# A change to a kernel

A Trainium2 kernel in raw Bass. Each change is traced through the code before it is run; then its result is given, and at the end why.

## The inputs

From the reference program:

~~~python
D_MODEL = 1024
BATCH = 1
SEQ = 1024
DEPTH = 1
N_MIXERS = 2
POOL_EXPAND = 2
D_POOL = POOL_EXPAND * D_MODEL
POOL_WINDOWS = (2, 4, 8, 16)
N_POOL_GROUPS = len(POOL_WINDOWS)
POOL_GROUP = D_POOL // N_POOL_GROUPS
HEAD_DIM = 64
N_HEADS = D_MODEL // HEAD_DIM
N_KV = 4
HPG = N_HEADS // N_KV
D_ATT = N_HEADS * HEAD_DIM
D_KV = N_KV * HEAD_DIM
N_BRANCH = 3
CMP_BLOCK = 32
CMP_STRIDE = 16
CMP_HIDDEN = 4 * HEAD_DIM
SEL_BLOCK = 64
SEL_TOPN = 8
WINDOW = 256
Q_BLOCK = 64
NSA_SPLITS = (D_ATT, D_KV, D_KV, D_KV, D_KV, D_KV, D_KV, D_ATT, N_BRANCH * N_HEADS)
NSA_VALUE_SLOTS = (2, 4, 6)
D_NSA_IN = sum(NSA_SPLITS)
N_POOL_LAYERS = (DEPTH + N_MIXERS - 1) // N_MIXERS
N_NSA_LAYERS = DEPTH // N_MIXERS
DN_ALPHA = (2.0 * DEPTH) ** 0.25
DN_BETA = (8.0 * DEPTH) ** -0.25
LN_EPS = 1e-5
NEG_INF = -1e30
FORCE_SCORE = 1e9
DEPTH_2 = 2
GRID_W = 64
CTX_LEN = 256
N_HEADS_2 = D_MODEL // HEAD_DIM
A_KV_HEADS = 4
A_GROUPS = N_HEADS_2 // A_KV_HEADS
A_WINDOW = 128
A_BLOCK = 128
def setup_inputs(seed=0):
    out = dict(first_inputs(seed))
    for name, value in second_inputs(seed + 1).items():
        if name != "x":
            out[name + "_2"] = value
    return out
def setup_inputs(seed=0):
    import zlib
    import numpy as np
    out = dict(_drawn_inputs(seed))
    spreads = {}
    factors = {'ln_b': 2.734,
     'pool_scale': 79.561,
     'b_ada_2': 8.0,
     'a_sink_2': 44.691,
     'b_rel_bias_2': 4.474,
     'ctx_2': 2.864}
    for name, (base, spread) in spreads.items():
        noise = np.random.default_rng([zlib.crc32(name.encode()), seed]).standard_normal(out[name].shape)
        drawn = base * np.exp(spread * noise) if base else spread * noise
        out[name] = __import__('jax').numpy.asarray(drawn.astype(out[name].dtype))
    for name, factor in factors.items():
        out[name] = (out[name] * factor).astype(out[name].dtype)
    return out
~~~

## The kernel

This version passes the check below. Parts that the changes do not touch are left out, as marked.

~~~python
from collections import namedtuple
from contextlib import ExitStack
import numpy as np
import concourse.bass as bass
from concourse import mybir
F32 = mybir.dt.float32
F32R = mybir.dt.float32r
ALU = mybir.AluOpType
ACT = mybir.ActivationFunctionType
P = 128
D = 1024
S = 1024
C = 256
TC = S + C
KT = D // P
HALF = 512
UNIT = KT * P
HD = 64
HEADS = 16
PAIRS = HEADS // 2
Q_SCALE = HD ** -0.5
# ... lines 22 to 24 left out
MASKED = -1e30
NO_MAX = 3e38
SLOTS = 4
GROUPS = 4
WINDOWS = (2, 4, 8, 16)
PAD = 16
W_SLOTS = 3
# ... lines 32 to 37 left out
A_UNIT = GROUPS * L1_UNITS + 4
AO_UNIT = A_UNIT + 20
B_UNIT = AO_UNIT + OUT_UNITS[0]
BO_UNIT = B_UNIT + 4 * PAIRS
# ... lines 42 to 48 left out
LAT_CHUNKS = [(0, HALF), (HALF, HALF)]
ALL_CHUNKS = LAT_CHUNKS + [(S, C)]
MOD_ORDER = ((2, 0, 1), (0, 2, 1))
MODS = tuple([(ch, k) for ch in order for k in range(KT)] for order in MOD_ORDER)
MOD_SLOTS = 4
ROW_SLOTS = 2
OUT_SLOTS = 4
LN_TILES = (list(range(8)), [0, 1, 2, 3, 8, 9, 4, 5, 6, 7], list(range(8)))
# ... lines 57 to 78 stand in the diff
B_PLAN = [[(kind, 0) for kind in "qkvgt"]] + [[(kind, j) for kind in "vqkg"] for j in range(1, PAIRS)]
PLANS = (A_PLAN, B_PLAN)
# ... lines 81 to 91 stand in the diff
        for kind, pair in stage:
            if kind == "t":
                row += [Chunk(0, kind, pair, n, None, t0, tn, 0, tn) for n, (t0, tn) in enumerate(turns)]
            else:
                spans = LAT_CHUNKS if layer == 1 and kind in "qg" else ALL_CHUNKS
# ... lines 97 to 100 left out
        row.sort(key=lambda c: (c.kind, c.pair, c.n) == ("g", PAIRS - 1, 1))
        stages.append([c._replace(index=index + n) for n, c in enumerate(row)])
        index += len(row)
    return stages, index
def out_chunks(layer, unit, index):
    early, first = ((0, 2), (0, 1))[layer], ((0, 2), (0,))[layer]
# ... lines 107 to 114 left out
A_CHUNK = GROUPS * L1_CHUNKS
A_STAGES, AO_CHUNK = lay_out(0, A_UNIT, A_CHUNK)
AO_CHUNKS = out_chunks(0, AO_UNIT, AO_CHUNK)
B_CHUNK = AO_CHUNK + len(AO_CHUNKS)
B_STAGES, BO_CHUNK = lay_out(1, B_UNIT, B_CHUNK)
# ... lines 120 to 137 left out
HI_COUNT = {c.index: n + 1 for n, c in enumerate(c for row in B_STAGES for c in row if c.kind in "qk")}
# ... lines 139 to 164 left out
        part = cut[min(parts - 1, int((past + t / 2) / total * parts))]
# ... lines 166 to 181 left out
Y_FIRST = (((0, HALF), (S, C)), ((0, HALF),))
# ... lines 183 to 188 left out
    for n, part in enumerate(parts):
# ... lines 190 to 197 left out
        self.eng, self.sem, self.base = eng, sem, 0
# ... lines 199 to 202 left out
def build(nc, a):
    ctx = ExitStack()
    sems = {}
    def sem(name):
        sems[name] = ctx.enter_context(nc.semaphore(name))
        return sems[name]
    base = (nc.sbuf_base + 63) // 64 * 64
    at = [base]
    limit = nc.sbuf_usable_end
    def sb(name, shape, dt=F32, offset=None):
        size = 4 * int(np.prod(shape[1:]))
        size = (size + 31) // 32 * 32
        where = at[0] if offset is None else offset
        assert where + size <= limit, (name, where + size - limit)
        if offset is None:
            at[0] += size
        return nc.alloc_sbuf_tensor_at(name, shape, dt, offset=where)
    w_hi = sb("w_hi", [P, W_SLOTS, UNIT], F32R)
    w_lo_at = at[0]
    w_lo = sb("w_lo", [P, W_SLOTS, UNIT], F32R)
# ... lines 223 to 230 left out
    sink_neg = sb("sink_neg", [P, HEADS])
    corr = sb("corr", [P, GROUPS, PAD])
# ... lines 233 to 236 left out
    var_eps = sb("var_eps", [P, ROW_SLOTS])
    minus_half = sb("minus_half", [P, 1])
# ... lines 239 to 246 stand in the diff
    act_buf = sb("act_buf", [P, KT, TC])
    region = at[0]
# ... lines 249 to 263 left out
    at[0] = region
    u_hi = sb("u_hi", [P, KT, TC], F32R)
    u_lo_at = at[0]
    u_lo = sb("u_lo", [P, KT, TC], F32R)
# ... lines 268 to 274 left out
    at[0] = act_at
    a_y = [sb(f"a_y{n}", [P, TC]) for n in range(2)]
    prob_t = sb("prob_t", [P, 2, 2, KEY_TILES, P])
    logits = [sb(f"logits{n}", [P, KEYS + 2]) for n in range(SLOTS)]
    shared_end = at[0]
    av = [None, sb("a_v1", [P, TC // P, P])]
# ... lines 281 to 288 stand in the diff
        return [sb(f"{name}_{part}", [P, length], F32R, offset=where) for part, where in zip(("hi", "lo"), places)]
    def both(name, length, at0, at1):
        return [pair_of(f"{name}{n}", length, where, where + 4 * length) for n, where in enumerate((at0, at1))]
    aq = both("aq", TC, after_u, after_u + 8 * TC)
    at[0] = after_u + 16 * TC
# ... lines 294 to 298 left out
    a_raw["v", 0] = sb("a_raw_v0", [P, TC], offset=ak_at + 8 * TC)
    a_raw.update((("q", m), raw_q) for m in range(PAIRS))
    at[0] = ak_at + 16 * TC
    av[0] = sb("a_v0", [P, TC // P, P])
# ... lines 303 to 317 stand in the diff
    pj = [bank(6), bank(7)]
    ps_first = [bank(4), bank(5)]
    ps_score = [bank(0, 2), bank(2, 2)]
    ps_pt = [bank(4), bank(5)]
    ps_out = bank(3)[:, HALF - P:HALF]
# ... lines 323 to 334 left out
    pj_done, pj_free = sem("pj_done"), [sem("pj_free0"), sem("pj_free1")]
    const_loaded, ctx_loaded = sem("const_loaded"), sem("ctx_loaded")
# ... lines 337 to 342 left out
    par_ready = sem("par_ready")
    mod_done, mod_split = sem("mod_done"), sem("mod_split")
    res_ready, res_stored = sem("res_ready"), sem("res_stored")
    res_loaded = [sem("res_loaded0"), sem("res_loaded1")]
    early_loaded = sem("early_loaded")
    rope_loaded, mask_loaded, rows_loaded = sem("rope_loaded"), sem("mask_loaded"), sem("rows_loaded")
    rope_turned, rope_scaled = sem("rope_turned"), sem("rope_scaled")
    rope_added, rows_hi = sem("rope_added"), sem("rows_hi")
    q_split, k_split, b_hi_done = sem("q_split"), sem("k_split"), sem("b_hi_done")
    tab_loaded, bias_ready = sem("tab_loaded"), sem("bias_ready")
    score_done, logit_done, prob_done = sem("score_done"), sem("logit_done"), sem("prob_done")
    rec_done, prob_scaled = sem("rec_done"), sem("prob_scaled")
    pt_done, pt_act, pt_dve = sem("pt_done"), sem("pt_act"), sem("pt_dve")
    pv_done, gate_tanh, gated = sem("pv_done"), sem("gate_tanh"), sem("gated")
    y_stored, y_loaded = sem("y_stored"), [sem(f"y_loaded{k}") for k in range(STAGED)]
    y_more, y_late_hi, y_late = [sem(f"y_more{k}") for k in range(STAGED)], sem("y_late_hi"), sem("y_late")
    y_hi_done, y_split, y_split_pool = sem("y_hi_done"), sem("y_split"), sem("y_split_pool")
    out_scaled, out_ready, last_ready = sem("out_scaled"), sem("out_ready"), sem("last_ready")
    out_stored = [sem(f"out_stored{s}") for s in range(OUT_SLOTS)]
    dve_step, pool_step = sem("dve_step"), sem("pool_step")
# ... lines 363 to 372 left out
    def col(t, n, lo=None, hi=None):
        lo, hi = lo or 0, hi or t.shape[2]
        return t[:, bass.ds(n, 1), lo:hi].rearrange("p a n -> p (a n)")
    def from_halves(ap):
# ... lines 377 to 383 stand in the diff
        if t == 0:
            return P, [(P, 0, 2 * P), ctx], [0, 1, 8, 9], P
# ... lines 386 to 395 stand in the diff
        return slice(n * turns, (n + 1) * turns) if there else None
    def out_bank(layer, g):
        aside = 0 <= g - (TILE0[layer] + (PAIRS - 1) * TILES[layer] - 1) < 3
        return (pj[EARLY[layer][0].index % 2][:, 0:P], True) if aside else (ps_out, False)
    def score_column(layer, t, c):
        return P + c - (first_key(layer, t) if layer == 0 and t >= S // P else 0)
    def key_tiles(layer, t):
        return (KEYS - first_key(layer, t)) // P
    def steps_of(layer, g):
        pair, t = divmod(g - TILE0[layer], TILES[layer])
        return pair, t, 2 * g
# ... lines 407 to 422 stand in the diff
            if n >= W_SLOTS:
                sp.wait_ge(pj_done, UNIT_END[n - W_SLOTS])
            if n - W_SLOTS in LAST_END:
                sp.wait_ge(last_done, LAST_END[n - W_SLOTS])
            slot = n % W_SLOTS
            sp.dma_start(w_raw[:, slot, :], a["weights"][UNIT_SRC[n]]).then_inc(w_loaded[slot], 16)
        def load_ada(n):
            after(sp, ada_done, n)
            sp.dma_start(w_ada[:, :], a["w_ada"][n]).then_inc(ada_loaded, 16)
# ... lines 432 to 436 left out
        for g in range(GROUPS):
            for u in range(L1_UNITS + (4 if g == GROUPS - 1 else 0)):
# ... lines 439 to 443 left out
                if g == GROUPS - 1 and u == 9:
                    sp.wait_ge(g_split, 8 * GROUPS)
                    sp.dma_start(act_buf[:, :, S:TC], a["ctx_t"]).then_inc(ctx_loaded, 16)
        for dst, src in ((rope_cos, "rope_cos"), (rope_sin, "rope_sin")):
            sp.dma_start(dst[:, :], a[src]).then_inc(rope_loaded, 16)
        load_unit(A_UNIT + 2)
        def store_residual(layer, n):
            t0, tn = ALL_CHUNKS[MOD_ORDER[layer][n]] if layer == 0 else LAT_CHUNKS[n]
            sp.wait_ge(res_ready, KT * (3 * layer + n + 1))
            sp.dma_start(residual[layer][:, :, t0:t0 + tn].rearrange("k p n -> p k n"), act_buf[:, :, t0:t0 + tn]).then_inc(res_stored, 16)
        def store_y(layer, pair):
            sp.wait_ge(gated, TILE0[layer] + (pair + 1) * TILES[layer])
            buf = y_buf[layer][pair % 2]
            sp.dma_start(staged[layer][pair], buf[:, :]).then_inc(y_stored, 16)
        def load_y(layer, loaded, spans, chunks):
            sp.wait_ge(pj_done, chunks)
            sp.wait_ge(y_stored, 16 * STAGED * (layer + 1))
            for k in range(STAGED):
                for t0, tn in spans:
                    sp.dma_start(y_all[:, k, t0:t0 + tn], staged[layer][k, :, t0:t0 + tn]).then_inc(loaded[k], 16)
        def load_early(layer):
            sp.wait_ge(logit_done, STEP0[layer] + 2 * (PAIRS - 1) * TILES[layer])
            for o in range(2):
                sp.dma_start(early[layer][:, o, :], residual[layer][o]).then_inc(early_loaded, 16)
        def load_res(layer, i):
            for c in RES[layer][i]:
                sp.dma_start(res[:, i % 2, c.t0:c.t0 + c.tn], residual[layer][c.pair, :, c.t0:c.t0 + c.tn]).then_inc(
                    res_loaded[i % 2], 16)
        def store_out(i):
            sp.wait_ge(out_ready, i + 1)
            sp.dma_start(a["out"][i], out_tile[:, i % OUT_SLOTS, :]).then_inc(out_stored[i % OUT_SLOTS], 16)
        def store_last():
            i = S // P - 1
            for h in range(2):
                half = slice(h * HALF, (h + 1) * HALF)
# ... lines 479 to 503 left out
        sp.dma_start(a_mask[:, :], a["a_mask"]).then_inc(mask_loaded, 16)
# ... lines 505 to 512 left out
        load_y(0, y_loaded, Y_FIRST[0], AO_CHUNK - 1)
        load_early(0)
        load_unit(AO_UNIT + 2)
# ... lines 516 to 521 stand in the diff
        store_residual(1, 1)
        for n in range(B_UNIT + 1, B_UNIT + 4):
            load_unit(n + W_SLOTS)
        for j in range(PAIRS - 1):
# ... lines 526 to 528 left out
            sp.wait_ge(bias_ready, (j + 1) * (2 * B_BUILDS))
            for h in range(2):
                load_tab(sp, j + 1, h)
            load_unit(n + 2)
            if j < STAGED:
                load_unit(n + 3)
                store_y(1, j)
        load_y(1, y_loaded, Y_FIRST[1], BO_CHUNK - 1)
        load_early(1)
        load_unit(BO_UNIT + 2)
        load_y(1, y_more, LAT_CHUNKS[1:], BO_CHUNK)
        load_out(1)
        for i in range(3, S // P - 1):
            store_out(i)
        store_last()
        for s in range(OUT_SLOTS):
            sp.wait_ge(out_stored[s], 16 * (S // P // OUT_SLOTS + (s == OUT_SLOTS - 1)))
        sp.wait_ge(res_stored, 16 * 5)
        sp.wait_ge(y_stored, 16 * 2 * STAGED)
    @block.gpsimd
    def _(pool):
        step = Chain(pool, pool_step)
        def split(n):
            slot = n % W_SLOTS
            pool.wait_ge(w_loaded[slot], 16 * (n // W_SLOTS + 1))
            pool.tensor_copy(w_hi[:, slot, :], w_raw[:, slot, :]).then_inc(w_hi_done, 1)
            pool.wait_ge(w_hi_done, n + 1)
            pool.tensor_tensor(w_lo[:, slot, :], w_raw[:, slot, :], w_hi[:, slot, :].bitcast(F32),
                               ALU.subtract).then_inc(w_split, 1)
# ... lines 558 to 591 left out
        def rope(kind, pair):
            n, raw = ROPES.index((kind, pair)), a_raw[kind, pair]
            pool.wait_ge(rope_turned, n + 1)
            pool.tensor_tensor(a_swap[:, :], a_swap[:, :], rope_sin[:, :], ALU.mult).then_inc(rope_scaled, 1)
            if pair:
                pool.tensor_tensor(raw[:, 0:S], raw[:, 0:S], rope_cos[:, :], ALU.mult).then_inc(rope_scaled, 1)
        def split_y(layer, *pairs):
            for k in pairs:
                if k < STAGED:
                    pool.wait_ge(y_loaded[k], Y_LOADS[layer])
                else:
                    pool.wait_ge(gated, TILE0[layer] + (k + 1) * TILES[layer])
                    pool.wait_ge(pj_done, (AO_CHUNK, BO_CHUNK)[layer] - 1)
                src = y_all[:, k, :] if k < STAGED else y_buf[layer][k % 2]
                for t0, tn in Y_FIRST[layer]:
                    ins = pool.tensor_copy(u_hi[:, k, t0:t0 + tn], src[:, t0:t0 + tn])
                ins.then_inc(y_hi_done, 1)
        def split_late(layer, *pairs):
            for k in pairs:
                if k < STAGED:
                    pool.wait_ge(y_more[k], 16 * (layer + 1))
                else:
                    pool.wait_ge(pj_done, (AO_CHUNK, BO_CHUNK)[layer])
                src = y_all[:, k, HALF:S] if k < STAGED else y_buf[layer][k % 2][:, HALF:S]
                pool.tensor_copy(u_hi[:, k, HALF:S], src).then_inc(y_late_hi, 1)
                pool.wait_ge(y_late_hi, (KT - 1) * layer + k + 1)
                pool.tensor_tensor(u_lo[:, k, HALF:S], src, u_hi[:, k, HALF:S].bitcast(F32), ALU.subtract).then_inc(y_late, 1)
# ... lines 619 to 629 left out
        for k in POOL_LOW[0]:
            pool.wait_ge(y_hi_done, k + 1)
            for t0, tn in Y_FIRST[0]:
                ins = pool.tensor_tensor(u_lo[:, k, t0:t0 + tn], y_all[:, k, t0:t0 + tn], u_hi[:, k, t0:t0 + tn].bitcast(F32),
# ... lines 634 to 638 left out
        pool.memset(bias[:, :, :, LAT_KEYS:KEYS], 0.0).then_inc(pool_step, 1)
# ... lines 640 to 642 left out
        for i in range(6):
            root(1, i)
            split(AO_UNIT + KT + W_SLOTS + i)
        root(1, 6)
        root(1, 7)
        split(B_UNIT + 2)
        root(1, 8)
# ... lines 650 to 702 stand in the diff
            pool.tensor_tensor(out, out, b_row[:, :], ALU.add).then_inc(out_ready, 1)
        for n in range(BO_UNIT + W_SLOTS, BO_UNIT + KT + W_SLOTS):
            split(n)
# ... lines 706 to 715 left out
    def _(pe):
        def product(out, w, x, first, last):
            (wh, wl), (xh, xl) = w, x
            pe.matmul(out, wh, xh, start=first, stop=False)
            pe.matmul(out, wh, xl, start=False, stop=False)
            return pe.matmul(out, wl, xh, start=False, stop=last)
# ... lines 722 to 738 left out
        def dense(c, unit, w0, xs, kts, h, low=None):
# ... lines 740 to 791 left out
        def work(layer, part):
            for c, lo, hi in part:
                out = pj[c.index % 2]
                if lo == 0:
                    after(pe, pj_free[c.index % 2], c.index // 2)
                    if c.unit is not None:
                        pe.wait_ge(w_split, c.unit + 1)
                if c.kind == "t":
                    rows = a_raw["v", c.pair] if layer == 0 else b_vt
                    if lo == 0:
                        for v in CHUNKS[layer]["v", c.pair]:
                            consumed(pe, v)
                    for t in range(c.t0 + lo, c.t0 + hi):
                        mm = pe.transpose(out[:, (t - c.t0) * P:(t - c.t0 + 1) * P], rows[:, t * P:(t + 1) * P], ident[:, :])
                else:
                    slot = c.unit % W_SLOTS
# ... lines 808 to 815 stand in the diff
            pair, t, s = steps_of(layer, g)
            if s:
                pe.wait_ge(logit_done, s)
            if t == 0 and layer == 0:
                pe.wait_ge(q_split, pair + 1)
                pe.wait_ge(k_split, pair // 4 + 1)
            elif t == 0:
# ... lines 823 to 840 stand in the diff
        def turn_probs(layer, g, h):
# ... lines 842 to 847 left out
            c0 = first_key(layer, t)
# ... lines 849 to 853 left out
            tiles = turned_values(layer, pair, t, h)
            if tiles is not None:
                rows = b_vt if layer == 1 else a_raw["v", 1]
                for v in CHUNKS[layer]["v", pair + 1 if layer == 1 else 1]:
                    consumed(pe, v)
                for c, tile in enumerate(range(tiles.start, tiles.stop)):
                    for n in range(2):
                        r = slice(n * HD, (n + 1) * HD)
                        at = (key_tiles(layer, t) + c) * HD
                        tr = pe.transpose(ps_pt[n][:, at:at + HD], rows[r, tile * P:(tile + 1) * P], ident[r, r])
            tr.then_inc(pt_done, 1)
        def outputs(layer, g):
# ... lines 866 to 871 left out
            if not aside and (layer == 1 or (t + 2) % TILES[0] < S // P):
                pe.wait_ge(logit_done, min(s + 6, STEP0[layer] + 2 * PAIRS * TILES[layer]))
            elif t == TILES[layer] - 1:
                after(pe, pj_free[EARLY[layer][0].index % 2], EARLY[layer][0].index // 2)
# ... lines 876 to 885 stand in the diff
                    mm = pe.matmul(out[r, :], v[:, tile, r], prob_t[:, g % 2, h, c, :], start=c == 0,
                                   stop=c == len(tiles) - 1)
            mm.then_inc(pv_done, 1)
        def project(layer, row, n, lo=0, hi=KT):
# ... lines 890 to 945 left out
        def attention(layer):
            first, end = TILE0[layer], TILE0[layer] + PAIRS * TILES[layer]
            for g in range(first, end):
# ... lines 949 to 952 left out
                if pair == PAIRS - 1:
                    if t == 3:
                        pe.wait_ge(gated, g - 1)
                    for part in PARTS[layer][pair][t]:
                        if part[0].kind == "g":
                            work(layer, [part])
                            continue
                        if part[0].n == 1:
                            pe.wait_ge(y_late, (KT - 1) * layer + part[2])
                            work(layer, [part])
                            continue
                        below = [k for k in POOL_LOW[layer] if k < part[2]]
                        pe.wait_ge(y_split, LOW_COUNT[0] * layer + part[2] - len(below))
# ... lines 966 to 1022 left out
            to_rows(2, i)
# ... lines 1024 to 1030 stand in the diff
            act.dma_start(dst, src).then_inc(const_loaded, 16)
        def wait_chunk(c):
            act.wait_ge(pj_done, c + 1)
        for s in pj_free:
            act.wait_ge(x_loaded[0], 16).then_inc(s, 2)
        for k in range(KT):
            act.wait_ge(x_loaded[k], 16)
            act.activation(x_hi[:, k, :], act_buf[:, k, 0:S], ACT.Copy).then_inc(x_hi_done, 1)
        act.wait_ge(const_loaded, 16 * len(loads))
# ... lines 1040 to 1082 left out
        def normalise(n, scaled):
# ... lines 1084 to 1087 left out
            act.activation(by_halves(x_hat[:, n % 2, :]), from_halves(ps_rows[s]), ACT.Identity, scale=rstd[:, s:s + 1],
                           bias=neg_mean[:, s:s + 1]).then_inc(ln_norm, 1)
        def take(layer, c):
            span, src = slice(c.t0, c.t0 + c.tn), pj[c.index % 2][:, 0:c.tn]
            if c.kind in "tpo":
                return
# ... lines 1094 to 1104 stand in the diff
                elif c.n == 0 and c.kind in "kv" and c.pair:
                    act.wait_ge(k_split, c.pair + (c.kind == "v"))
                raw = a_raw[c.kind, c.pair]
# ... lines 1108 to 1130 stand in the diff
            s += h
            act.wait_ge(logit_done, s + 1)
            c0, end, n, lg = first_key(layer, t), KEYS + 1 - layer, s % SLOTS, logits[s % SLOTS]
            act.activation(lg[:, c0:end], lg[:, c0 + 1:end + 1], ACT.Exp, scale=-1.0,
                           bias=neg_max[:, n:n + 1], accum_out=row_sum[:, n:n + 1]).then_inc(prob_done, 1)
        def divide(layer, g, h):
# ... lines 1137 to 1140 left out
            act.activation(pr, pr, ACT.Copy, scale=row_rec[:, n:n + 1]).then_inc(prob_scaled, 1)
# ... lines 1142 to 1261 left out
    def _(dve):
        step = Chain(dve, dve_step)
        def wait_chunk(c):
            dve.wait_ge(pj_done, c + 1)
        start_at_one(dve, x_loaded[0], 16, (ada_done, u_used))
# ... lines 1267 to 1273 stand in the diff
            for h in range(2):
                if g == 0 and i == 1:
# ... lines 1276 to 1279 left out
            src, lo, sh = u, 0, 1
            for n in range(g + 1):
                dst = win[n % 2]
                lo += sh
                step(dve.tensor_tensor(dst[:, lo:PAD + S], src[:, lo:PAD + S], src[:, lo - sh:PAD + S - sh], ALU.add))
                src, sh = dst, 2 * sh
# ... lines 1286 to 1447 left out
        def take(layer, c):
            span, src, free = slice(c.t0, c.t0 + c.tn), pj[c.index % 2][:, 0:c.tn], pj_free[c.index % 2]
            if c.kind == "p":
                residual_sum(layer, c)
            elif c.kind == "t":
                dve.wait_ge(pj_done, c.index + 1)
                v = av[c.pair] if layer == 0 else bv[c.pair % 2]
                dve.tensor_copy(v[:, c.t0:c.t0 + c.tn, :], pj[c.index % 2][:, 0:c.tn * P].rearrange(
# ... lines 1456 to 1472 stand in the diff
            n, c0 = s % SLOTS, first_key(layer, t)
# ... lines 1474 to 1490 stand in the diff
            n = s % SLOTS
            dve.reciprocal(row_rec[:, n:n + 1], row_sum[:, n:n + 1]).then_inc(rec_done, 1)
        def take_probs(layer, g, h):
# ... lines 1494 to 1498 left out
            tiles = turned_values(layer, pair, t, h)
# ... lines 1500 to 1504 left out
        def gate_output(layer, g):
            pair, t, _ = steps_of(layer, g)
            consumed(dve, CHUNKS[layer]["g", pair][t // 4])
# ... lines 1508 to 1514 stand in the diff
            src = y_all[:, k, :] if k < STAGED else y_buf[layer][k % 2]
            for t0, tn in Y_FIRST[layer] if k < KT - 1 else y_spans(layer)[n:n + 1]:
                ins = dve.tensor_tensor(u_lo[:, k, t0:t0 + tn], src[:, t0:t0 + tn], u_hi[:, k, t0:t0 + tn].bitcast(F32), ALU.subtract)
            ins.then_inc(y_split, 1)
# ... lines 1519 to 1662 left out
    units, span = [], np.arange(P)
# ... lines 1664 to 1670 left out
    for kind, n in (part for stage in A_PLAN for part in stage):
# ... lines 1672 to 1678 left out
    for kind, j in (part for stage in B_PLAN for part in stage):
# ... lines 1680 to 1687 left out
def turned(x):
    return x.T.reshape(KT, P, -1).transpose(1, 0, 2)
def by_feature(v):
    return v.reshape(-1, P).T
def shape_tables():
    t = {"ident": np.eye(P)}
# ... lines 1694 to 1711 stand in the diff
    a_mask[:, 0], a_mask[:, 2], a_mask[:, 5] = before, behind, before
    a_mask = a_mask.reshape(P, 9 * P)
    t["a_mask"] = a_mask
    freq = np.float32(10000.0) ** (-(p % 16).astype(np.float32) / np.float32(16))
    tok = np.arange(S)
# ... lines 1717 to 1721 left out
def kernel(**inputs):
# ... lines 1723 to 1725 left out
    arrays = shape_tables()
# ... lines 1727 to 1729 left out
    arrays["x_t"], arrays["ctx_t"] = turned(x["x"][0]), turned(x["ctx_2"][0])
    arrays["c_rows"] = np.stack([x["c_2"][0], x["c_ctx_2"]])
    arrays["vecs"] = np.concatenate([by_feature(x[n]) for n in ("ln_g", "ln_b")]
                                    + [by_feature(x[n][0]) for n in ("ln_g_2", "ln_b_2")]
# ... lines 1734 to 1742 stand in the diff
    aps["out"] = nc.dram_tensor("out", (S // P, P, D), F32, kind="ExternalOutput").ap()
    build(nc, aps)
    r = run_bass_kernel_spmd(nc, [{n + "_in": v for n, v in arrays.items()}], core_ids=[0])
    return r.results[0]["out"].reshape(1, S, D)
~~~

## The check

Each version is built for the chip and then run in the instruction-level simulator with its race detector on. The run must end, and the outputs must be finite and agree with the reference within bounds. A version can fail by a data race, a semaphore race, a deadlock, NaN or inf, wrong values, a read of memory that it has not written, or a refusal by the build. The simulator fills memory that was never written with NaN and refuses most reads of bytes that still belong to an earlier tile.

## Change 1, to the kernel above

~~~diff
--- before.py
+++ after.py
@@ -57,22 +57,21 @@
 LN0 = (0, 8, 18)
 GRID = 64
 ROWS = S // GRID
-KEY_COL = (0, 8, 24, 32)
-COL_TYPE = (0, 1, 1, 2)
-KEY_ROWS, KEY_COLS = 12, 32
-LAT_KEYS = KEY_ROWS * KEY_COLS
+BAND = P // ROWS
+LAT_KEYS = 3 * P
 KEYS = LAT_KEYS + C
 KEY_TILES = KEYS // P
-TAB_R, TAB_C = 23, 63
-TAB_RUN = TAB_R * TAB_C - (7 * TAB_C + 15)
-TAB_ROWS = 16
-B_BUILDS = 6
-LAST_BIAS_USE = ((1, 6), (1, 7), (0, 0), (0, 2), (0, 3), (0, 4))
+TAB = 2 * ROWS - 1
+TAB_RUN = (ROWS - 1) * TAB + ROWS + BAND
+BIAS_FIRST = (0, -1, -1)
+MASK_AT = (0, 2 * P, 5 * P)
+B_BUILDS = 3
+LAST_BIAS_USE = (0, 6, 7)
 TILES = (S // P + C // P, S // P)
 TILE0 = (0, PAIRS * TILES[0])
 STEP0 = tuple(2 * t for t in TILE0)
 B_STEPS = 2 * TILES[1]
-V_TILE, V_TURNS, V_TILES = (0, 3), (2, 3), (S // P + C // P, 18)
+V_TILE, V_TURNS, V_TILES = (0, 3), (2, 2), (S // P + C // P, S // P + C // P)
 STAGED = PAIRS - 2
 A_PLAN = [[("k", 0), ("q", 0), ("v", 0), ("g", 0), ("t", 0)], [("q", 1), ("g", 1)], [("q", 2), ("k", 1), ("g", 2)],
           [("q", 3), ("v", 1), ("g", 3)]] + [[("q", j), ("g", j)] for j in range(4, PAIRS)]
@@ -81,11 +80,11 @@
 ROPES = [part for stage in A_PLAN for part in stage if part[0] in "qk"]
 A_START = [("k", 2), ("q", 2), ("k", 0), ("v", 2), ("q", 0), ("v", 0), ("k", 1), ("q", 1), ("v", 1)] + [("g", n) for n in range(3)] + [("t", n) for n in range(3)]
 B_START = [("q", 0), ("k", 0), ("v", 0), ("k", 2), ("v", 2), ("q", 1), ("k", 1), ("v", 1), ("g", 0), ("g", 1)]
-B_START += [("t", n) for n in range(5)]
+B_START += [("t", n) for n in range(3)]
 STARTS = (A_START, B_START)
 Chunk = namedtuple("Chunk", "index kind pair n unit t0 tn k0 steps")
 def lay_out(layer, unit, index):
-    turns = ([(0, 4), (4, 4), (8, 2)], [(0, 4), (4, 4), (8, 4), (12, 4), (16, 2)])[layer]
+    turns = [(0, 4), (4, 4), (8, 2)]
     stages = []
     for stage in PLANS[layer]:
         row = []
@@ -239,8 +238,6 @@
     neg_max = sb("neg_max", [P, SLOTS])
     row_sum = sb("row_sum", [P, SLOTS])
     row_rec = sb("row_rec", [P, SLOTS])
-    row_mask = sb("row_mask", [P, 2, KEY_ROWS])
-    col_mask = sb("col_mask", [P, 3, KEY_COLS])
     ada_at = at[0]
     w_ada = sb("w_ada", [P, UNIT])
     act_at = at[0]
@@ -281,8 +278,8 @@
     a_mask = sb("a_mask", [P, 9 * P])
     assert at[0] <= region
     b_y = [sb(f"b_y{n}", [P, S], offset=act_at + n * 4 * S) for n in range(2)]
-    bv = [None, sb("b_v1", [P, 18, P], offset=shared_end)]
-    assert shared_end + 4 * 18 * P <= region
+    bv = [None, sb("b_v1", [P, TC // P, P], offset=shared_end)]
+    assert shared_end + 4 * TC <= region
     y_buf = (a_y, b_y)
     y_all = sb("y_all", [P, KT, TC], offset=u_lo_at)
     def pair_of(name, length, *places):
@@ -303,15 +300,16 @@
     rope_cos = sb("rope_cos", [P, S])
     rope_sin = sb("rope_sin", [P, S])
     bk1_at, bq1_at, bv0_at = after_u, after_u + 8 * TC, after_u + 8 * (TC + S)
-    bv[0] = sb("b_v0", [P, 18, P], offset=bv0_at)
+    bv[0] = sb("b_v0", [P, TC // P, P], offset=bv0_at)
     bk0_at = bv0_at + 4 * 18 * P
     bk = both("bk", TC, bk0_at, bk1_at)
     bq = both("bq", S, bk0_at + 8 * TC, bq1_at)
     at[0] = bk0_at + 8 * (TC + S)
     early = (sb("early0", [P, 2, TC], offset=after_u), sb("early1", [P, 2, S], offset=bk0_at))
-    b_vt = sb("b_vt", [P, 18 * P])
-    bias = sb("bias", [P, 2, 2, KEYS])
-    tab = [sb("tab0", [P, TAB_ROWS * TAB_C], offset=ada_at), sb("tab1", [P, TAB_ROWS * TAB_C])]
+    b_vt = sb("b_vt", [P, TC])
+    bias = sb("bias", [P, 2, B_BUILDS, KEYS])
+    tab = [sb(f"tab{h}", [P, ROWS, TAB], offset=ada_at + 4 * h * ROWS * TAB) for h in range(2)]
+    b_mask = sb("b_mask", [P, 7 * P])
     psum = ctx.enter_context(nc.psum_tensor("psum", [P, 8 * HALF], F32))
     def bank(n, count=1):
         return psum[:, n * HALF:(n + count) * HALF]
@@ -377,7 +375,7 @@
         return ap.rearrange("p (h k n) -> p k h n", h=2, n=HD)
     def by_halves(ap):
         return ap.rearrange("p (k h n) -> p k h n", h=2, n=HD)
-    def a_tile(t):
+    def key_span(t):
         latent, ctx = KEYS - C, (KEYS - C, S, C)
         if t >= S // P:
             return latent, [ctx], [8, 9], 3 * P
@@ -386,10 +384,14 @@
         if t == S // P - 1:
             return P, [(P, (t - 1) * P, 2 * P), ctx], [t - 1, t, 8, 9], 5 * P
         return 0, [(0, (t - 1) * P, 3 * P), ctx], [t - 1, t, t + 1, 8, 9], 0
-    def b_window(rows, half, cb):
-        return rows.rearrange("p (r c) -> p r c", c=GRID)[:, 4 * half:4 * half + KEY_ROWS, KEY_COL[cb]:KEY_COL[cb] + KEY_COLS]
+    def in_bands(rows, n):
+        return rows[:, 0:S].rearrange("p (b r c) -> p r b c", c=BAND, r=ROWS)[:, n * ROWS // 2:(n + 1) * ROWS // 2]
+    def by_rows(ap):
+        return ap.rearrange("p (r b c) -> p r b c", b=S // P, c=BAND)
+    def half_columns(rows, n):
+        return rows[:, 0:S].rearrange("p (r c) -> p r c", c=GRID)[:, :, n * GRID // 2:(n + 1) * GRID // 2]
     def first_key(layer, t):
-        return a_tile(t)[0] if layer == 0 else 0
+        return key_span(t)[0]
     def turned_values(layer, pair, t, h):
         n, turns = 2 * (t - V_TILE[layer]) + h, V_TURNS[layer]
         there = (pair < PAIRS - 1 if layer == 1 else pair == 3) and 0 <= n < V_TILES[layer] // turns
@@ -407,16 +409,15 @@
     def y_tile(layer, buf, t):
         if layer == 0:
             return buf[:, t * P:(t + 1) * P]
-        half, cb = t // 4, t % 4
-        return buf[:, half * HALF:(half + 1) * HALF].rearrange("p (r c) -> p r c", c=GRID)[:, :, cb * 16:(cb + 1) * 16]
+        return buf[:, :].rearrange("p (r c) -> p r c", c=GRID)[:, :, t * BAND:(t + 1) * BAND]
     def y_spans(layer):
         return ((ALL_CHUNKS[0], ALL_CHUNKS[2], ALL_CHUNKS[1]), LAT_CHUNKS)[layer]
     def mod_count(layer, ch):
         return len(MODS[0]) * layer + KT * (MOD_ORDER[layer].index(ch) + 1)
     def load_tab(sp, j, h):
         table = a["bias_tab"][bass.ds(2 * j + h, 1)]
-        runs = bass.AP(tensor=table.tensor, offset=table.offset, ap=[[TAB_C, 8], [1, 16], [1, TAB_RUN]])
-        sp.dma_start(tab[h][:, 0:TAB_RUN], runs).then_inc(tab_loaded, 16)
+        runs = bass.AP(tensor=table.tensor, offset=table.offset, ap=[[TAB, ROWS], [1, BAND], [1, TAB_RUN]])
+        sp.dma_start(tab[h].rearrange("p r c -> p (r c)")[:, 0:TAB_RUN], runs).then_inc(tab_loaded, 16)
     @block.sync
     def _(sp):
         def load_unit(n):
@@ -516,6 +517,7 @@
         load_y(0, y_more, LAT_CHUNKS[1:], AO_CHUNK)
         for h in range(2):
             load_tab(sp, 0, h)
+        sp.dma_start(b_mask[:, :], a["b_mask"]).then_inc(mask_loaded, 16)
         load_out(0)
         store_residual(1, 0)
         load_unit(B_UNIT + W_SLOTS)
@@ -650,53 +652,46 @@
         root(1, 9)
         residuals(1, 0)
         def bias_tile(j, b):
-            half, kind, slot = b // 3, b % 3, b % 2
-            d = -4 * half
-            e = -8 * kind
-            r0, c0 = 11 - d, 31 - e
+            lo = 0 if b == 1 else P
             for h in range(2):
-                back, tile = LAST_BIAS_USE[b]
-                pool.wait_ge(logit_done, (j - back) * B_STEPS + (STEP0[1] + 2 * tile + h + 1))
-                src = tab[h][:, :].rearrange("p (r c) -> p r c", c=TAB_C)
-                src = src[:, r0 - KEY_ROWS + 1:r0 + 1, c0 - KEY_COLS + 1:c0 + 1][:, ::-1, ::-1]
-                dst = bias[:, h, slot, 0:LAT_KEYS].rearrange("p (r c) -> p r c", c=KEY_COLS)
-                cm = col_mask[:, kind, :].rearrange("p (a c) -> p a c", a=1).to_broadcast([P, KEY_ROWS, KEY_COLS])
-                rm = row_mask[:, half, :].rearrange("p (r a) -> p r a", a=1).to_broadcast([P, KEY_ROWS, KEY_COLS])
-                step(pool.tensor_tensor(dst, src, cm, ALU.add))
-                pool.tensor_tensor(dst, dst, rm, ALU.add).then_inc(bias_ready, 1)
+                if j:
+                    pool.wait_ge(logit_done, STEP0[1] + (j - 1) * B_STEPS + 2 * LAST_BIAS_USE[b] + h + 1)
+                dst = bias[:, h, b, lo:LAT_KEYS].rearrange("p (g r c) -> p g r c", r=ROWS, c=BAND)
+                mask = b_mask[:, MASK_AT[b]:MASK_AT[b] + LAT_KEYS - lo].rearrange("p (g r c) -> p g r c", r=ROWS, c=BAND)
+                for g in range((LAT_KEYS - lo) // P):
+                    at = (1 - BIAS_FIRST[b] - g) * BAND
+                    ins = pool.tensor_tensor(dst[:, g], tab[h][:, :, at:at + BAND][:, ::-1, ::-1], mask[:, g], ALU.add)
+                ins.then_inc(bias_ready, 1)
         def first_bias(j):
             pool.wait_ge(tab_loaded, (j + 1) * 32)
-            for b in range(2):
+            for h in range(2):
+                flat = tab[h].rearrange("p r c -> p (r c)")[:, 0:TAB_RUN]
+                step(pool.tensor_scalar(flat, flat, 1.0 / Q_SCALE, None, ALU.mult))
+            for b in range(1 if j else B_BUILDS):
                 bias_tile(j, b)
+        pool.wait_ge(mask_loaded, 32)
         first_bias(0)
         residuals(1, 1)
         for n in range(B_UNIT, B_UNIT + 4):
             split(n + W_SLOTS)
         for j in range(PAIRS):
             n, more = B_UNIT + 4 * (j + 1), j + 1 < PAIRS
-            bias_tile(j, 2)
+            if j:
+                bias_tile(j, 1)
             if more:
                 split(n + W_SLOTS)
-            if not more:
-                split_y(1, 0, 1)
-            bias_tile(j, 3)
-            if not more:
-                split_y(1, 2, 3, 4)
-            bias_tile(j, 4)
+            if j:
+                bias_tile(j, 2)
             if more:
                 split(n + 1 + W_SLOTS)
-            else:
-                split_y(1, 5, 6)
-                split_late(1, 0, 1, 2, 3)
-            bias_tile(j, 5)
-            if not more:
-                split_late(1, 4, 5, 6)
-                split(BO_UNIT + 2)
-            if more:
                 first_bias(j + 1)
                 split(n + 2 + W_SLOTS)
                 if j + 2 < PAIRS:
                     split(n + 3 + W_SLOTS)
+            else:
+                split_y(1, *range(KT - 1))
+                split_late(1, *range(KT - 1))
+                split(BO_UNIT + 2)
         def add_row(t):
             pool.wait_ge(out_scaled, t + 1)
             out = out_tile[:, t % OUT_SLOTS, :]
@@ -808,8 +803,11 @@
                     for n in range(lo, hi):
                         k = c.k0 + n
                         w = slice(k * P, (k + 1) * P)
-                        mm = product(out[:, 0:c.tn], (w_hi[:, slot, w], w_lo[:, slot, w]),
-                                     (u_hi[:, k, c.t0:c.t0 + c.tn], u_lo[:, k, c.t0:c.t0 + c.tn]), n == 0, n == c.steps - 1)
+                        if layer == 1 and c.kind == "g":
+                            xs = half_columns(u_hi[:, k, :], c.n), half_columns(u_lo[:, k, :], c.n)
+                        else:
+                            xs = u_hi[:, k, c.t0:c.t0 + c.tn], u_lo[:, k, c.t0:c.t0 + c.tn]
+                        mm = product(out[:, 0:c.tn], (w_hi[:, slot, w], w_lo[:, slot, w]), xs, n == 0, n == c.steps - 1)
                 if hi == c.steps:
                     mm.then_inc(pj_done, 1)
         def scores(layer, g):
@@ -823,18 +821,14 @@
                 for c in CHUNKS[1]["q", pair] + CHUNKS[1]["k", pair]:
                     consumed(pe, c)
             (qh, ql), (kh, kl) = (aq[pair % 2], ak[pair // 4]) if layer == 0 else (bq[pair % 2], bk[pair % 2])
-            if layer == 0:
-                spans = [(c, n, lambda k, k0=k0, n=n: k[:, k0:k0 + n]) for c, k0, n in a_tile(t)[1]]
-            else:
-                spans = [(0, LAT_KEYS, lambda k: b_window(k[:, 0:S], t // 4, t % 4)), (LAT_KEYS, C, lambda k: k[:, S:TC])]
-            for c, n, keys in spans:
+            for c, k0, n in key_span(t)[1]:
                 at = score_column(layer, t, c)
                 for m, (q, k) in enumerate(((qh, kh), (qh, kl), (ql, kh))):
                     for h in range(2):
                         r = slice(h * HD, (h + 1) * HD)
                         if m == 0 and h == 1 and at + n > HALF and g >= 3 and not out_bank(layer, g - 3)[1]:
                             pe.wait_ge(gated, g - 2)
-                        mm = pe.matmul(ps_score[h][:, at:at + n], q[r, t * P:(t + 1) * P], keys(k[r, :]),
+                        mm = pe.matmul(ps_score[h][:, at:at + n], q[r, t * P:(t + 1) * P], k[r, k0:k0 + n],
                                        start=m == 0, stop=m == 2)
                         if m == 2 and c == KEYS - C:
                             mm.then_inc(score_done, 1)
@@ -876,10 +870,7 @@
             if t == 0 and pair == 0:
                 for c in CHUNKS[layer]["t", 0]:
                     consumed(pe, c)
-            if layer == 0:
-                v, tiles = av[pair // 4], a_tile(t)[2]
-            else:
-                v, tiles = bv[pair % 2], [t % 4 * 4 + t // 4 + n for n in range(3)] + [16, 17]
+            v, tiles = (av[pair // 4], bv[pair % 2])[layer], key_span(t)[2]
             for c, tile in enumerate(tiles):
                 for h in range(2):
                     r = slice(h * HD, (h + 1) * HD)
@@ -1024,7 +1015,7 @@
     @block.scalar
     def _(act):
         loads = [(ident[:, :], a["ident"]), (vecs[:, :], a["vecs"]),
-                 (corr[:, :, :], a["corr"]), (row_mask[:, :, :], a["row_mask"]), (col_mask[:, :, :], a["col_mask"]),
+                 (corr[:, :, :], a["corr"]),
                  (sink_neg[:, :], bass.AP(tensor=a["sink"].tensor, offset=0, ap=[[0, P], [1, HEADS]])),
                  (c_in[:, :, :], bass.AP(tensor=a["c_rows"].tensor, offset=0, ap=[[0, P], [D, 2], [1, D]]))]
         for dst, src in loads:
@@ -1094,11 +1085,15 @@
             act.wait_ge(pj_done, c.index + 1)
             if c.kind == "g":
                 y = y_buf[layer][c.pair % 2]
+                if layer == 1:
+                    out, src = half_columns(y, c.n), src.rearrange("p (r c) -> p r c", c=GRID // 2)
+                else:
+                    out = y[:, span]
                 if c.n == 0 and c.pair >= 2:
                     act.wait_ge(y_stored, 16 * (STAGED * layer + c.pair - 1))
                 elif c.n == 0 and c.pair == 0:
                     act.wait_ge(res_stored, 16 * (3 + 2 * layer))
-                act.activation(y[:, span], src, ACT.Tanh, scale=0.5).then_inc(gate_tanh, 1)
+                act.activation(out, src, ACT.Tanh, scale=0.5).then_inc(gate_tanh, 1)
             elif layer == 0:
                 if c.n == 0 and c.kind == "q" and c.pair:
                     act.wait_ge(q_split, c.pair)
@@ -1108,23 +1103,23 @@
                 act.activation(raw[:, span], src, ACT.Copy, scale=Q_SCALE if c.kind == "q" else 1.0).then_inc(
                     pj_free[c.index % 2], 1)
             elif c.kind == "q":
-                hi = bq[c.pair % 2][0]
-                act.activation(hi[:, span].rearrange("p (b r c) -> p b r c", b=4, r=8),
-                               src.rearrange("p (r b c) -> p b r c", b=4, r=8), ACT.Copy).then_inc(b_hi_done, 1)
+                act.activation(in_bands(bq[c.pair % 2][0], c.n), by_rows(src), ACT.Copy).then_inc(b_hi_done, 1)
             elif c.kind == "k":
-                act.activation(bk[c.pair % 2][0][:, span], src, ACT.Copy, scale=Q_SCALE).then_inc(b_hi_done, 1)
+                hi = bk[c.pair % 2][0]
+                if c.n < 2:
+                    ins = act.activation(in_bands(hi, c.n), by_rows(src), ACT.Copy)
+                else:
+                    ins = act.activation(hi[:, span], src, ACT.Copy)
+                ins.then_inc(b_hi_done, 1)
             else:
                 if c.n == 0 and c.pair == 1:
                     act.wait_ge(pj_done, CHUNKS[1]["t", 0][-1].index + 1)
                 elif c.n == 0 and c.pair:
                     act.wait_ge(pt_done, STEP0[1] + 2 * ((c.pair - 2) * TILES[1] + V_TILE[1]) + V_TILES[1] // V_TURNS[1])
                 if c.n < 2:
-                    for cb in range(4):
-                        dst = b_vt[:, cb * HALF + c.n * C:cb * HALF + (c.n + 1) * C].rearrange("p (r c) -> p r c", c=KEY_COLS)
-                        ins = act.activation(dst, src.rearrange("p (r c) -> p r c", c=GRID)[
-                            :, :, KEY_COL[cb]:KEY_COL[cb] + KEY_COLS], ACT.Copy)
+                    ins = act.activation(in_bands(b_vt, c.n), by_rows(src), ACT.Copy)
                 else:
-                    ins = act.activation(b_vt[:, 16 * P:18 * P], src, ACT.Copy)
+                    ins = act.activation(b_vt[:, span], src, ACT.Copy)
                 ins.then_inc(pj_free[c.index % 2], 1)
         def probs(layer, g, h):
             pair, t, s = steps_of(layer, g)
@@ -1267,7 +1262,7 @@
         for k in range(KT):
             dve.wait_ge(x_hi_done, k + 1)
             dve.tensor_tensor(x_lo[:, k, :], act_buf[:, k, 0:S], x_hi[:, k, :].bitcast(F32), ALU.subtract).then_inc(x_split, 1)
-        dve.wait_ge(const_loaded, 16 * 7)
+        dve.wait_ge(const_loaded, 16 * 5)
         step(dve.tensor_scalar(sink_neg[:, :], sink_neg[:, :], -1.0, None, ALU.mult))
         def window(g, i):
             w = WINDOWS[g]
@@ -1456,17 +1451,20 @@
                     "p (t n) -> p t n", n=P)).then_inc(free, 1)
             elif c.kind == "g":
                 dve.wait_ge(gate_tanh, GATE_COUNT[c.index])
-                y = y_buf[layer][c.pair % 2][:, span]
+                y = y_buf[layer][c.pair % 2]
+                if layer == 1:
+                    y, src = half_columns(y, c.n), src.rearrange("p (r c) -> p r c", c=GRID // 2)
+                else:
+                    y = y[:, span]
                 dve.scalar_tensor_tensor(y, y, 1.0, src, ALU.add, ALU.mult).then_inc(free, 1)
-            elif layer == 1 and c.kind == "q":
+            elif layer == 1 and c.kind in "qk":
                 dve.wait_ge(b_hi_done, HI_COUNT[c.index])
-                hi, lo = (x[:, span].rearrange("p (b r c) -> p b r c", b=4, r=8) for x in bq[c.pair % 2])
-                dve.tensor_tensor(lo, src.rearrange("p (r b c) -> p b r c", b=4, r=8), hi.bitcast(F32),
-                                  ALU.subtract).then_inc(free, 1)
-            elif layer == 1 and c.kind == "k":
-                dve.wait_ge(b_hi_done, HI_COUNT[c.index])
-                hi, lo = (x[:, span] for x in bk[c.pair % 2])
-                dve.scalar_tensor_tensor(lo, src, Q_SCALE, hi.bitcast(F32), ALU.mult, ALU.subtract).then_inc(free, 1)
+                hi, lo = (bq if c.kind == "q" else bk)[c.pair % 2]
+                if c.n < 2:
+                    hi, lo, src = in_bands(hi, c.n), in_bands(lo, c.n), by_rows(src)
+                else:
+                    hi, lo = hi[:, span], lo[:, span]
+                dve.tensor_tensor(lo, src, hi.bitcast(F32), ALU.subtract).then_inc(free, 1)
         def logit(layer, g, h):
             pair, t, s = steps_of(layer, g)
             s += h
@@ -1474,17 +1472,17 @@
             if s >= SLOTS:
                 dve.wait_ge(pt_done, s - SLOTS + 1)
             if layer == 0:
-                start, m0 = sink_neg[:, 2 * pair + h:2 * pair + h + 1], a_tile(t)[3]
+                start, m0 = sink_neg[:, 2 * pair + h:2 * pair + h + 1], key_span(t)[3]
                 add = a_mask[:, m0:m0 + KEYS - c0]
                 if t < 2:
                     step(dve.tensor_copy(logits[n][:, KEYS + 1:KEYS + 2], start))
             else:
-                b = 3 * (t // 4) + COL_TYPE[t % 4]
-                start, add = NO_MAX, bias[:, h, b % 2, :]
+                b = 0 if t == 0 else 2 if t == TILES[1] - 1 else 1
+                start, add = NO_MAX, bias[:, h, b, c0:KEYS]
                 dve.wait_ge(bias_ready, pair * (2 * B_BUILDS) + (2 * b + h + 1))
             dve.wait_ge(score_done, s + 1)
-            dve.tensor_tensor_reduce(logits[n][:, c0 + 1:KEYS + 1], ps_score[h][:, score_column(layer, t, c0):score_column(layer, t, KEYS)], add, -1.0,
-                                     start, ALU.add, ALU.min, neg_max[:, n:n + 1]).then_inc(logit_done, 1)
+            dve.tensor_tensor_reduce(logits[n][:, c0 + 1:KEYS + 1], ps_score[h][:, score_column(layer, t, c0):score_column(layer, t, KEYS)], add,
+                                     (-1.0, -Q_SCALE)[layer], start, ALU.add, ALU.min, neg_max[:, n:n + 1]).then_inc(logit_done, 1)
         def invert(g, h):
             s = 2 * g + h
             dve.wait_ge(prob_done, s + 1)
@@ -1508,7 +1506,7 @@
             dve.wait_ge(pv_done, g + 1)
             (out, _), y = out_bank(layer, g), y_tile(layer, y_buf[layer][pair % 2], t)
             if layer == 1:
-                out = out.rearrange("p (r c) -> p r c", c=16)
+                out = out.rearrange("p (r c) -> p r c", c=BAND)
             dve.scalar_tensor_tensor(y, out, 0.5, y, ALU.mult, ALU.mult).then_inc(gated, 1)
         def low_y(layer, k, n=0):
             dve.wait_ge(y_hi_done, (KT - 1 + len(ALL_CHUNKS)) * layer + k + n + 1)
@@ -1694,18 +1692,16 @@
     n = np.arange(PAD)
     t["corr"] = np.broadcast_to(np.stack([w / np.minimum(n + 1, w) for w in WINDOWS]), (P, GROUPS, PAD))
     p = np.arange(P)
-    rr, qq = p // 16, p % 16
-    row_mask = np.zeros((P, 2, KEY_ROWS))
-    for half in range(2):
-        first = np.clip(8 * half + rr - 4, 0, ROWS - 8)[:, None]
-        key = 4 * half + np.arange(KEY_ROWS)
-        row_mask[:, half] = np.where((key >= first) & (key < first + 8), 0, MASKED)
-    col_mask = np.zeros((P, 3, KEY_COLS))
-    for kind, cb in enumerate((0, 1, 3)):
-        first = np.clip(cb * 16 + qq - 8, 0, GRID - 16)[:, None]
-        key = KEY_COL[cb] + np.arange(KEY_COLS)
-        col_mask[:, kind] = np.where((key >= first) & (key < first + 16), 0, MASKED)
-    t["row_mask"], t["col_mask"] = row_mask, col_mask
+    rr, qq = (n[:, None, None, None] for n in (p // BAND, p % BAND))
+    key_r, key_c = np.arange(ROWS)[:, None], np.arange(BAND)
+    b_mask = []
+    for band, (lo, hi) in zip((0, 1, GRID // BAND - 1), ((0, 2), (0, 3), (GRID // BAND - 2, GRID // BAND))):
+        key_col = np.arange(lo, hi)[:, None, None] * BAND + key_c
+        first_row = np.clip(rr - 4, 0, ROWS - 8)
+        first_col = np.clip(band * BAND + qq - 8, 0, GRID - 16)
+        seen = (key_r >= first_row) & (key_r < first_row + 8) & (key_col >= first_col) & (key_col < first_col + 16)
+        b_mask.append(np.where(seen, 0, MASKED).reshape(P, -1))
+    t["b_mask"] = np.concatenate(b_mask, axis=1)
     col = np.arange(P)
     before, behind = (np.where(seen, 0, MASKED) for seen in (col[None] >= p[:, None], col[None] <= p[:, None]))
     a_mask = np.zeros((P, 9, P))
@@ -1734,9 +1730,9 @@
                                     + [by_feature(x["pool_scale"][0]), by_feature(x["b_ada_2"])], axis=1)
     arrays["ln_g3"], arrays["ln_b3"] = x["ln_g_2"][1:2], x["ln_b_2"][1:2]
     arrays["sink"] = x["a_sink_2"][:, [8 * (jj // 4) + 4 * h + jj % 4 for jj in range(PAIRS) for h in range(2)]]
-    tab = np.zeros((HEADS, TAB_R, TAB_C), np.float32)
-    tab[:, 4:19, 16:47] = x["b_rel_bias_2"][0]
-    arrays["bias_tab"] = tab[:, ::-1, ::-1].reshape(HEADS, TAB_R * TAB_C)
+    tab = np.zeros((HEADS, TAB, TAB), np.float32)
+    tab[:, 8:23] = x["b_rel_bias_2"][0]
+    arrays["bias_tab"] = tab[:, ::-1, ::-1].reshape(HEADS, TAB * TAB)
     arrays = {n: np.ascontiguousarray(v, dtype=np.float32) for n, v in arrays.items()}
     nc = bacc.Bacc("TRN2", target_bir_lowering=False, num_devices=1, dynamic_dma_scratch_size=2048)
     aps = {n: nc.dram_tensor(n + "_in", v.shape, F32, kind="ExternalInput").ap() for n, v in arrays.items()}
~~~

### Trace

1. Hunks in order.
- Constants: BAND = 128//16 = 8, TAB = 31, TAB_RUN = 15·31+16+8 = 489, B_BUILDS = 3, LAST_BIAS_USE = (0,6,7), layer 1 V_TURNS 2 and V_TILES 10.
- B_START and `turns`: three "t" chunks in layer 1.
- SBUF: row_mask and col_mask go. bv, b_vt and tab shrink, bias grows to three builds, b_mask is new, and both tabs sit at ada_at.
- Helpers: key_span, in_bands, by_rows, half_columns, y_tile, load_tab.
- sync: the b_mask DMA increments mask_loaded.
- gpsimd: bias_tile, first_bias and the pair loop are rewritten.
- PE: the gate operand, score spans and value tiles change.
- ACT: five constant loads, and new q/k/v/g destinations.
- DVE: const_loaded 16*5, q/k low parts, logit scale -Q_SCALE, and output view c=BAND.
- Host: b_mask and the 31×31 table.

2. Constant loads. The list holds ident, vecs, corr, sink_neg and c_in, five in all. DVE waits `16 * 5` and ACT waits `16 * len(loads)`, so both see the full count. Any other literal count would lie in omitted lines.

3. Space. After after_u the new b_vt (5120), bias (2·3·640·4 = 15360) and b_mask (3584) begin at the relative byte 8·2304+9216+18432 = 46080 and end at 70144. The old end was 46080+9216+10240+4032 = 69568. That is 576 more, and removing the two masks gives back 96+384 = 480 ahead of it. Net growth is 96 bytes; the total cannot be formed from the printed lines. The tabs take 2·1984 = 3968 of w_ada's 4096.

4. Does the tab DMA stay in bounds? Partition (15,7) starts at 15·31+7 = 472, and 472+489 = 961 = 31·31, exactly the head's table. Build reads use `at = (1 - BIAS_FIRST[b] - g) * BAND`: b=0 gives 8, 0; b=1 gives 16, 8, 0; b=2 gives 16, 8. The highest element read is 15·31+23 = 488, below 489, so no unloaded byte is read.

5. Is the bias value right? tab[p][r][c] = Table[r+rr][c+qq], and Table is the reversed padded array. The reversed read gives pad[15+r-rr][23-at+c-qq]. With rel at pad rows 8 to 22, the rel row is 7+r-rr. The column is 15+8(first+g)+c-qq, which is 15 plus the column distance. Both match, and columns stay in 0..30. The table holds zeros outside the rel rows, so masked places stay finite.

6. Masks. Shapes broadcast to [128, g, 16, 8] with widths 256, 384, 256, in all 896 = 7P, at MASK_AT 0, 256, 640. Band 1 stands for tiles 1 to 6: first_col relative to band t-1 is qq for each, because 8t+qq-8 never exceeds 47 there. Tile 0 clips to 0 and tile 7 to 48; both need two bands. The values hold.

7. Scale. K is now copied unscaled; tab is multiplied by 1/Q_SCALE = 8; the reduction scales by -Q_SCALE after the add, in the place where -1.0 was. The logits are therefore -(q·k/8 + bias), and masked ones stay hugely positive before `scale=-1.0`. The Exp bias neg_max is in the same units.

8. Token order. `in_bands` writes (b r c) from `by_rows` (r b c): chunk 0 fills rows 0–7 of all bands, chunk 1 rows 8–15. Query tile t is band t, and key_span gives bands t-1..t+1 plus tiles 8 and 9. V goes through the same order, and ten tiles are turned in 4+4+2. The output is read as 16×8 into columns 8t..8t+7 of every row, so y is row-major again.

9. Gate chunks. `half_columns` gives columns 32n..32n+31 in 16 rows, 512 moving columns. Tiles 0–3 need chunk 0 and 4–7 chunk 1, which agrees with `CHUNKS[layer]["g", pair][t // 4]`. In B_START the q1, k1 and v1 chunks stand before g0, so on the listed order u is needed whole before g0. The stationary and PSUM shapes are unchanged.

10. PSUM. Layer 1 tile 0 scores go at 256..511 and 512..767; the middle tiles start at 128. Neither segment crosses a 2 KiB bank. ps_out, at columns 384–511 of bank 3, lies beyond the h=1 scores, which end at column 256 of bank 3. Turned values end at (5+2)·64 = 448, inside 512.

11. b_vt reuse. ACT waits pt_done to STEP0[1]+2((pair-2)·8+3)+5. Turns are n = 0..4, from tile 3 h0 to tile 5 h0, so the last is step 2·3+4 and its count is +5. The number closes exactly.

12. Bias reuse. For j ≥ 1 the wait is STEP0[1]+(j-1)·16+2·LAST+h+1. Tile 0 uses b0, tile 6 is the last user of b1, tile 7 of b2. DVE waits pair·6+2b+h+1, and builds occur in that order. The sync engine waits 6(j+1) before reloading tab, after all three builds. Only the last Pool instruction of each head's part of a build increments; each core takes its own share in order, and completion needs all eight cores, so the earlier parts are written.

13. Does dropping the j = 0 wait open a race with layer 0 memory? The build follows tab_loaded and ten `root(1, …)` calls, which belong to layer 1's normalisation and so should follow layer 0's finished projection. The earlier memset of columns 384–639 now begins at byte 52736 instead of 56832; its guard is among omitted lines. That remains a risk that cannot be settled here.

14. b_mask bytes. The DMA follows `load_y(0, y_more, …, AO_CHUNK)`, which waits for the last layer 0 gate chunk, issued by PE in pair 7 after q_split for pair 7. The last rope is then over. mask_loaded 16 was met by a_mask long before, and 32 needs both loads in full.

15. Deadlock. On entering iteration j, Pool has split through unit B_UNIT+4j+6, and pair j's units end at 4j+3. Its waits for tiles 6 and 7 of pair j-1 and for tile 0 of pair j therefore need nothing later. At j = 7, split_y follows builds that wait only for pair 6, and BO units 0 and 1 were split at j = 6. No cycle appears.

16. Pair 7's first half. Tokens 0–511 are now complete only after tile 7, not tile 3. Pair 6 waits for the whole pair's gated. The wait ahead of pair 7's hi copy is left out. Layer 0's span order puts context (tiles 8, 9) second, which suits a split begun after all tiles, but this is not proof.

17. Weighing. Address arithmetic, counts and values all close. What remains open is the omitted guard for pair 7's first half, then the memset's guard; either would show as a race. The riskiest new access that closes is the tab read, closed by TAB_RUN = 489 against element 488. The forecast is a pass, with a race as the main alternative.

Verdict before the run: it passes the check (chance of passing: 75 in 100).

### Result

The version failed with a data race.

~~~text
RaceCondition: Single-core race (core 0)
READ(u_lo_82) without proper synchronization with prior op WRITE(y_all_101) that updates y_loaded0 to 48, but this READ only waited on y_loaded0 >= 32. The prior op is SDMA packets on HWDGE queue of SP (qSPDynamicHW) engines 0,1,2,3,4,5,6,7,8,9,10,11,12,13,14,15 (#263 on engine 0).
Prior Instruction I-627 :  SP DMACopy wait:S[y_stored]>=192 out=[dt.float32@y_all_101_set:[[10240, 128], [1, 512]]] in=[dt.float32@staged1_set:[[1024, 128], [1, 512]]] queue=qSPDynamicHW mode=Copy oob_is_err=True cce_op=AluOpType.bypass single_packet=False ant_dge_precooked=True  update:S[y_loaded0]+=16
Current Instruction I-16968 :  PE Matmult out=[dt.float32@psum_set+3584:[[4096, 128], [1, 512]]] in=[dt.float32r@u_lo_82_set+32:[[10240, 128], [64, 16], [1, 32]], dt.float32r@w_hi_49_set:[[3072, 128], [1, 128]]] start_tensor_calc=False stop_tensor_calc=False tile_size=(128, 128) tile_position=(0, 0) 
~~~

## Trying a fix

By the message, SP DMA I-627 writes y_all[:, 0, 0:512], raising y_loaded0 to 48, unordered with PE's read. y_all shares u_lo's bytes. The read, offset 32 with [64,16] and [1,32], is half_columns(u_lo, 1) of a layer 1 gate. Chunk (g, 7, 1) is sorted last, index BO_CHUNK - 1. load_y(1, y_loaded, ...) waits pj_done for BO_CHUNK - 1, all chunks before it. That sufficed when it read tokens 512 to 1023; the changed `xs` reads every row, so tokens 0 to 511 too. The first-half load must wait for BO_CHUNK. split_y has the same slip: for k = 6 it overwrites u_hi after BO_CHUNK - 1. Raising these two waits keeps the column gates; layer 0 keeps AO_CHUNK - 1.

~~~diff
--- before.py
+++ after.py
@@ -536,5 +536,5 @@
                 load_unit(n + 3)
                 store_y(1, j)
-        load_y(1, y_loaded, Y_FIRST[1], BO_CHUNK - 1)
+        load_y(1, y_loaded, Y_FIRST[1], BO_CHUNK)
         load_early(1)
         load_unit(BO_UNIT + 2)
@@ -604,5 +604,5 @@
                 else:
                     pool.wait_ge(gated, TILE0[layer] + (k + 1) * TILES[layer])
-                    pool.wait_ge(pj_done, (AO_CHUNK, BO_CHUNK)[layer] - 1)
+                    pool.wait_ge(pj_done, (AO_CHUNK - 1, BO_CHUNK)[layer])
                 src = y_all[:, k, :] if k < STAGED else y_buf[layer][k % 2]
                 for t0, tn in Y_FIRST[layer]:
~~~

Both overwrites now follow the last gate product, and the staged pairs' split_y inherits the order through y_loaded. The gate comes before every output chunk in pj_done order and its weight unit is split earlier, so no cycle is expected. No space or count changes. The main risk is a hidden fault: the left-out hi copy of pair 7's first half may still wait for tile 3, while its columns are complete only after tile 7. Chance of passing: 62 in 100.

The patched version deadlocked.

~~~text
DeadlockException: Deadlock detected!
simulate(): machine quiescent with 44 timeline(s) still parked — deadlock:
  core 0 I-1657: parked on SemWait { wait: SyncWait { sync_type: semaphore, id: 169, ant_name: Some("y_loaded0"), wait_mode: sem_ge_imm, wait_value: Some(48), wait_reg: None }, receive_overhead_ns: 35 }
  core 0 I-1659: parked on DeviceAcquire { device: Engine { engine: Pool, component: WAIT_STAGE }, role: OTHER, parts: DeviceParts { mask: 65535, mode: 0 } }
  core 0 I-1661: parked on DeviceAcquire { device: Engine { engine: Pool, component: WAIT_STAGE }, role: OTHER, parts: DeviceParts { mask: 65535, mode: 0 } }
  core 0 I-1663: parked on DeviceAcquire { device: Engine { engine: Pool, component: WAIT_STAGE }, role: OTHER, parts: DeviceParts { mask: 65535, mode: 0 } }
[cut]
~~~

### A second try, on top of the first

The race message is gone, but the first patch fell short: the deadlock follows from its new wait. Pool sits at y_loaded0 >= 48, SP's first-half load. The message is cut; likely SP waits for pj_done BO_CHUNK, whose last count is chunk (g, 7, 1). Pool had split that chunk's unit before split_y, so PE is likely stopped at a wait for DVE ahead of a gate part. Likely cycle: gate product behind DVE, DVE's `low_y` behind Pool, Pool behind SP, SP behind the gate product. The load cannot go earlier, so the gate product must. All gate parts of layer 1 now run at tile 0 of pair 7. Their bank needs only chunk BO_CHUNK - 3 taken, a k chunk that pair 7's scores already wait for.

~~~diff
--- before.py
+++ after.py
@@ -943,9 +943,12 @@
                 turn_probs(layer, g, 0)
                 if pair == PAIRS - 1:
+                    if layer == 1 and t == 0:
+                        work(layer, [p for n in range(TILES[layer]) for p in PARTS[layer][pair][n] if p[0].kind == "g"])
                     if t == 3:
                         pe.wait_ge(gated, g - 1)
                     for part in PARTS[layer][pair][t]:
                         if part[0].kind == "g":
-                            work(layer, [part])
+                            if layer == 0:
+                                work(layer, [part])
                             continue
                         if part[0].n == 1:
~~~

The gate product now no longer stands behind DVE's `low_y`, so SP, Pool, DVE and PE no longer wait in a ring, and the overwrite remains ordered. Chunk indices and pj_done order stay as they were; ACT and DVE take the chunk where they did. The bank differs from the one lent to outputs. Open risks are the left-out part layout and pair 7's left-out hi copy, which may still follow only tile 3 and show as a race. Chance of passing: 56 in 100.

The patched version passed the check.

The run confirms that the gate parts of layer 1's pair 7 can go first without deadlock or race; the patched version was not run on a chip. The fault is cured, giving up the spread of those parts over pair 7's tiles. The split_y wait was not tested alone. The second try's ring rests on a cut message and on left-out lines, so it is inferred. Its sentence that all gate parts of layer 1 move is too wide: only those that `PARTS` lists for pair 7 do. "so the gate product must" is too strong: with a count of its own, each k's load might instead follow the gate part that read it, if the left-out layout puts that part ahead of the work that needs the new k.

## Why change 1 failed

The deciding rule: a wait that counts finished chunks frees only bytes that no later chunk reads, unless another wait orders that read before the overwrite. It comes from the code. The deadlock, as inferred, adds its counterpart: a raised count is free of deadlock only if its producer stands, in its own engine's order, ahead of every wait fed, directly or through other engines, by work that the consumer does behind its wait for that count.

A chip would be exposed too: the Trainium skill states that engines synchronize only through semaphores, so staged y can replace u before the matmul reads it.

The trace in hindsight. Step 9 went wrong by stopping early. It recorded that "`half_columns` gives columns 32n..32n+31 in 16 rows" and drew only that u must be whole before g0. It never asked when those bytes are overwritten.

The printed `y_all` placement at `u_lo_at`, the sort key, `Y_FIRST` and the `load_y` call with `BO_CHUNK - 1` would have shown the overlap. Step 16 came close, naming pair 6's `gated` wait, but passed over the next line, `pool.wait_ge(pj_done, (AO_CHUNK, BO_CHUNK)[layer] - 1)`, which has the same stale meaning for `u_hi`. Step 14 examined a `load_y` of layer 0 only. Step 17 was therefore wrong to leave only two guards open and to say that the counts all close.

The open worries of steps 13 and 16, the memset and pair 7's first half, concern left-out lines that the repair does not alter, and the patched version passed. The sums in steps 3, 4, 10 and 11 recount correctly. Step 15's bound `B_UNIT+4j+6` is one too high at j = 7: `split(n + 3 + W_SLOTS)` is skipped at j = 6, so Pool has then split only through `B_UNIT+4j+5`, which is BO unit 1. Pair 7's units end at 4j+3, so the step's conclusion stands.

To carry over. When a change widens or reorders what a late chunk reads, recheck every wait of the form "all chunks but the last" that lets a DMA or engine overwrite the operand, including tensors placed at the same offset under another name. Before raising such a wait, check that the last chunk is not itself issued behind work that needs the new data which the overwrite brings.
